# A change to a kernel

A Trainium2 kernel in raw Bass. Each change is traced through the code before it is run; then its result is given, and at the end why.

## The inputs

From the reference program:

~~~python
D_MODEL = 1024
BATCH = 1
SEQ = 2048
DEPTH = 1
CHUNK = 64
N_META = 16
Q_BLOCK = 128
MIX_WIDTH = D_MODEL
EPS = 1e-6
NEG = -1e30
DA_HEADS = 4
DA_WIDTH = MIX_WIDTH // 2
DA_V_DIM = DA_WIDTH // DA_HEADS
DA_HEAD_DIM = DA_V_DIM // 2
DA_QK = DA_HEADS * 2 * DA_HEAD_DIM
MLA_HEADS = 4
MLA_WIDTH = MIX_WIDTH - DA_WIDTH
MLA_V = MLA_WIDTH // MLA_HEADS
MLA_NOPE = 128
MLA_ROPE = 64
MLA_Q_RANK = D_MODEL // 4
MLA_KV_RANK = D_MODEL // 8
ROPE_THETA = 10000.0
IN_SIZES = (DA_QK, DA_QK, DA_WIDTH, MLA_Q_RANK, MLA_KV_RANK, MLA_ROPE)
IN_WIDTH = sum(IN_SIZES)
IN_SPLITS = tuple(int(s) for s in np.cumsum(IN_SIZES)[:-1])
D_FF = 4 * D_MODEL
kernel_name = "hymba_diffattn_mla_sandwich_block"
_drawn_inputs = setup_inputs
def setup_inputs(seed: int = 0) -> dict:
    key = jax.random.key(seed)
    ks = jax.random.split(key, 24)
    f32 = jnp.float32
    def nrm(k, shape, scale):
        return jax.random.normal(k, shape, f32) * scale
    def gain(k, shape):
        return 1.0 + 0.02 * jax.random.normal(k, shape, f32)
    return {
        "x": nrm(ks[0], (BATCH, SEQ, D_MODEL), 1.0),
        "meta_tokens": nrm(ks[1], (N_META, D_MODEL), 1.0),
        "g_attn_pre": gain(ks[2], (DEPTH, D_MODEL)),
        "w_in": nrm(ks[3], (DEPTH, D_MODEL, IN_WIDTH), D_MODEL ** -0.5),
        "da_lambda_q1": nrm(ks[4], (DEPTH, DA_HEAD_DIM), 0.1),
        "da_lambda_k1": nrm(ks[5], (DEPTH, DA_HEAD_DIM), 0.1),
        "da_lambda_q2": nrm(ks[6], (DEPTH, DA_HEAD_DIM), 0.1),
        "da_lambda_k2": nrm(ks[7], (DEPTH, DA_HEAD_DIM), 0.1),
        "g_da_sub": gain(ks[8], (DEPTH, DA_V_DIM)),
        "g_mla_q": gain(ks[9], (DEPTH, MLA_Q_RANK)),
        "w_mla_q_up": nrm(ks[10], (DEPTH, MLA_Q_RANK, MLA_HEADS * (MLA_NOPE + MLA_ROPE)), MLA_Q_RANK ** -0.5),
        "g_mla_kv": gain(ks[11], (DEPTH, MLA_KV_RANK)),
        "w_mla_kv_up": nrm(ks[12], (DEPTH, MLA_KV_RANK, MLA_HEADS * (MLA_NOPE + MLA_V)), MLA_KV_RANK ** -0.5),
        "w_o": nrm(ks[13], (DEPTH, MIX_WIDTH, D_MODEL), MIX_WIDTH ** -0.5),
        "g_attn_post": gain(ks[14], (DEPTH, D_MODEL)),
        "g_mlp_pre": gain(ks[15], (DEPTH, D_MODEL)),
        "w_ff1": nrm(ks[16], (DEPTH, D_MODEL, D_FF), D_MODEL ** -0.5),
        "w_ff2": nrm(ks[17], (DEPTH, D_FF, D_MODEL), D_FF ** -0.5),
        "g_mlp_post": gain(ks[18], (DEPTH, D_MODEL)),
    }
def setup_inputs(seed=0):
    import zlib
    import numpy as np
    out = dict(_drawn_inputs(seed))
    spreads = {}
    factors = {'g_da_sub': 26.389,
     'g_mla_q': 8.0,
     'g_mla_kv': 8.0,
     'g_attn_post': 10.396,
     'g_mlp_pre': 38.593,
     'g_mlp_post': 62.882,
     'da_lambda_k1': 4.626,
     'da_lambda_q2': 4.882}
    for name, (base, spread) in spreads.items():
        noise = np.random.default_rng([zlib.crc32(name.encode()), seed]).standard_normal(out[name].shape)
        drawn = base * np.exp(spread * noise) if base else spread * noise
        out[name] = __import__('jax').numpy.asarray(drawn.astype(out[name].dtype))
    for name, factor in factors.items():
        out[name] = (out[name] * factor).astype(out[name].dtype)
    return out
~~~

## The kernel

This version passes the check below. Parts that the changes do not touch are left out, as marked.

~~~python
import math
from contextlib import ExitStack
import numpy as np
import concourse.bass as bass
from concourse import mybir
F32 = mybir.dt.float32
F32R = mybir.dt.float32r
ALU = mybir.AluOpType
ACT = mybir.ActivationFunctionType
AX = mybir.AxisListType
P = 128
D = 1024
SEQ = 2048
META = 16
L = SEQ + META
CHUNK = 64
NT = SEQ // P
# ... lines 18 to 20 left out
LOWEST = -3.0e38
DA_H, DA_HD, DA_V = 4, 64, 128
MLA_H, NOPE, ROPE, MLA_V = 4, 128, 64, 128
QR, KVR = 256, 128
# ... lines 25 to 29 left out
DA_SCALE = DA_HD ** -0.5
MLA_SCALE = (NOPE + ROPE) ** -0.5
TOK_CHUNKS = [(0, META)] + [(META + 512 * i, 512) for i in range(SEQ // 512)]
LP = 2176
# ... lines 34 to 40 left out
def hold(engine, sem, value):
    engine.wait_ge(sem, value)
    engine.nop(nofuse=True)
def flat(ap):
    return ap.rearrange("a p n -> p (a n)")
def aligned(nc, ctx, name, shape, dt=F32, side="left"):
# ... lines 47 to 50 left out
class Memory:
# ... lines 52 to 56 left out
    def sb(self, name, shape, dt=F32):
        return aligned(self.nc, self.ctx, name, shape, dt)
    def ps(self, name, cols=512):
        return self.ctx.enter_context(self.nc.psum_tensor(name, [P, cols], F32))
    def sem(self, name):
        self.sems.append(self.nc.alloc_semaphore(name))
        return self.sems[-1]
# ... lines 64 to 89 left out
        for sem in self.stored:
            engine.wait_ge(sem, 32 * 2 * DA_W // P)
def in_proj(nc, io, scr, u_hi, u_lo, ident, g_col, eps, cv_w, up, shared):
    NM, NQ, FIRST, STEP = 2 * DA_W // P, len(EVEN_CHUNKS), 2, 2
# ... lines 94 to 97 left out
    with ExitStack() as ctx:
        mem = Memory(nc, ctx, io.used)
# ... lines 100 to 108 left out
        ps = [mem.ps(f"qk_ps{q}") for q in range(NQ - 1)] + [pt[0][:, 0:512]]
# ... lines 110 to 196 left out
        def _(act):
            def stats(n):
                v, rows = n % NX, TILES[n][1]
                act.wait_ge(x_loaded[v], 16 * (n // NX) + 16)
                act.activation(junk[0:rows, :], xt[0:rows, v, :], ACT.Square,
                               accum_out=ssq[0:rows, v:v + 1]).then_inc(ssq_ready, 1)
                act.wait_ge(ssq_ready, n + 1)
                act.activation(std[0:rows, v:v + 1], ssq[0:rows, v:v + 1], ACT.Sqrt,
                               bias=eps[0:rows, :], scale=1.0 / D).then_inc(std_ready, 1)
# ... lines 206 to 255 left out
        def _(dve):
            def scale(n):
# ... lines 258 to 359 left out
def cv_proj(nc, io, scr, u_hi, u_lo, ident, g_col, eps, cv_w, up, shared, ahead):
    W = CV_W
    NP = 4
    with ExitStack() as ctx:
        mem = Memory(nc, ctx, io.used)
# ... lines 365 to 376 left out
        ps = [mem.ps(f"cv_ps{i}") for i in range(2)]
# ... lines 378 to 430 left out
        def _(pool):
# ... lines 432 to 435 left out
            for k in range(QR // P):
                pool.tensor_scalar(up.q_raw[:, k], up.q_raw[:, k], up.g_q[:, k:k + 1], 1.0, ALU.mult, ALU.mult).then_inc(up.gained, 1)
            pool.wait_ge(up.kv_loaded, 16 * 3)
            for part in range(2):
                pool.tensor_scalar(up.kv_raw[:, part], up.kv_raw[:, part], up.g_kv[:, :], 1.0, ALU.mult, ALU.mult).then_inc(up.gained, 1)
        @stage.scalar
        def _(act):
# ... lines 443 to 451 left out
            def stats(n):
                rows = TILES[n][1]
                act.wait_ge(sums_ready, n + 1)
                act.activation(junk[0:rows, :], ps[n % 2][0:rows, 0:QR], ACT.Square,
                               accum_out=ssq[0:rows, n % 2, 0:1]).then_inc(ssq_ready, 1)
                act.wait_ge(ssq_ready, 2 * n + 1)
                act.activation(junk[0:rows, 0:KVR], ps[n % 2][0:rows, QR:QR + KVR], ACT.Square,
                               accum_out=ssq[0:rows, n % 2, 1:2]).then_inc(ssq_ready, 1)
                act.wait_ge(ssq_ready, 2 * n + 2)
                act.activation(std[0:rows, n % 2, 0:1], ssq[0:rows, n % 2, 0:1], ACT.Sqrt,
                               bias=eps[0:rows, :], scale=1.0 / QR)
                act.activation(std[0:rows, n % 2, 1:2], ssq[0:rows, n % 2, 1:2], ACT.Sqrt,
                               bias=eps[0:rows, :], scale=1.0 / KVR).then_inc(root_ready, 1)
# ... lines 465 to 484 left out
            for n in range(N):
# ... lines 486 to 489 left out
                act.activation(v_out[0:rows, n % 2], ps[m % 2][0:rows, :], ACT.Copy).then_inc(v_copied, 1)
        @stage.vector
        def _(dve):
# ... lines 493 to 497 left out
            def normalise(n):
# ... lines 499 to 502 left out
                dve.tensor_tensor(tmp[0:rows, u, 0], ps[u][0:rows, kr:kr + ROPE], trig[0:rows, u, 0], ALU.mult).then_inc(rot_ready, 1)
                dve.tensor_tensor(tmp[0:rows, u, 1], ps[u][0:rows, swapped:swapped + ROPE], trig[0:rows, u, 1],
                                  ALU.mult).then_inc(rot_ready, 1)
                dve.wait_ge(root_ready, n + 1)
                dve.reciprocal(rstd[0:rows, u], std[0:rows, u]).then_inc(rstd_ready, 1)
# ... lines 508 to 515 left out
                dve.tensor_scalar(cn[0:rows, u, QR:kr], ps[u][0:rows, QR:kr], rstd[0:rows, u, 1:2], None,
                                  ALU.mult).then_inc(cn_ready, 1)
# ... lines 518 to 585 left out
def load_latent_piece(sp, scr, up, q):
    for src, dst in ((scr.c_hi, up.c_hi), (scr.c_lo, up.c_lo)):
        sp.dma_start(f32(dst[:, :, 512 * q:512 * q + 512]), src[:, 0:QR // P, META + 512 * q:META + 512 * q + 512]).then_inc(up.c_loaded[q], 16)
# ... lines 589 to 620 left out
def mla_up(nc, io, scr, ident, up, ahead, shared):
    KQ = QR // P
    NPC = SEQ // 512
    with ExitStack() as ctx:
        mem = Memory(nc, ctx, io.used)
# ... lines 626 to 638 left out
        NB = 8
        ps = [mem.ps(f"mu_ps{i}") for i in range(NB)]
# ... lines 641 to 690 left out
        def _(sp):
# ... lines 692 to 701 left out
            for j, src in enumerate((io.lam_q1, io.lam_k1, io.lam_q2, io.lam_k2)):
                sp.dma_start(ahead.lam[:, j], src.broadcast_to([P, DA_HD])).then_inc(ahead.lam_loaded, 16)
# ... lines 704 to 718 left out
        def _(pool):
            for r, i in enumerate(ropes):
                dst = slot(pool, i)
                pool.wait_ge(rot_ready, 2 * r + 2)
                pool.tensor_tensor(dst, rot[:, r % 2, 0], rot[:, r % 2, 1], ALU.add).then_inc(taken["pool"], 1)
        @stage.scalar
        def _(act):
            act.wait_ge(up.gained, KQ)
            act.activation(w_hi[:, :, NQF:WQ], q_raw[:, :, NQF:WQ], ACT.Copy).then_inc(rope_w_hi, 1)
            for i, (kind, *_) in enumerate(jobs):
                if i in WO_AT:
                    part = WO_AT[i]
                    act.wait_ge(wo_loaded[part], 16)
                    if part:
                        act.preload_act_table_set("natural_log_exp_and_others")
                        act.wait_ge(sums_ready, jobs.index(("vo", 1, 1)) + 1)
# ... lines 735 to 743 left out
        def _(dve):
            dve.wait_ge(rope_w_hi, 1)
            dve.tensor_tensor(w_lo[:, :, NQF:WQ], q_raw[:, :, NQF:WQ], f32(w_hi[:, :, NQF:WQ]), ALU.subtract).then_inc(rope_w_lo, 1)
            for i, (kind, *args) in enumerate(jobs):
# ... lines 748 to 750 left out
                if kind in ("turn", "fold"):
                    hi, lo = folded(i)
                    dve.wait_ge(fold_hi_ready, folds.index(i) + 1)
                    dve.tensor_tensor(lo, at(i)[:, :], f32(hi), ALU.subtract).then_inc(taken["dve"], 1)
                elif kind == "rope":
                    r = ropes.index(i)
# ... lines 757 to 760 left out
                    for part in range(2):
                        dve.tensor_tensor(rot[:, r % 2, part], ps[(first_banks[i] + part) % NB][:, :],
                                          trig[:, part, cols(args[0])], ALU.mult).then_inc(rot_ready, 1)
# ... lines 764 to 768 left out
        def _(pe):
            def three(to, terms):
                steps = [(w, c, wi, ci) for w, c in terms for wi, ci in ((0, 0), (0, 1), (1, 0))]
                for n, (w, c, wi, ci) in enumerate(steps):
                    m = pe.matmul(to, w[wi], c[ci], start=n == 0, stop=n == len(steps) - 1)
                return m
            def made(job):
                pe.wait_ge(taken["dve"], taken_by[jobs.index(job)])
            for i, (kind, *args) in enumerate(jobs):
# ... lines 778 to 803 left out
                else:
# ... lines 805 to 812 left out
                    for part in range(2 if kind == "rope" else 1):
                        w0 = n * P if kind == "q" else NQF + part * NR + n * P
                        m = three(ps[(first_banks[i] + part) % NB][:, :],
                                  [((w_hi[:, k, w0:w0 + P], w_lo[:, k, w0:w0 + P]), (c_hi[:, k, cols(piece)], c_lo[:, k, cols(piece)]))
                                   for k in range(KQ)])
                m.then_inc(sums_ready, 1)
    return stage
UP_OUTS = 8
def row_chunks(i):
    width = META + P * (i + 1)
# ... lines 823 to 828 stand in the diff
def tiles_ahead(nc, mem, ctx, wide):
    ahead = Arrays()
    sb = lambda name, shape, dt: aligned(nc, ctx, f"ahead_{name}", shape, dt)
    ahead.keys = wide[:, :, 0:L]
    ahead.bias = sb("bias", [P, L], F32)
    ahead.q = sb("q", [P, 2, 2, 512], F32R)
    ahead.lam = sb("lam", [P, 4, DA_HD], F32)
# ... lines 836 to 845 left out
def load_q(sp, scr, ahead, h, g):
    for j, src in enumerate((scr.qk_hi, scr.qk_lo)):
        sp.dma_start(f32(ahead.q[64 * j:64 * j + 64, g % 2]),
                     by_component(src, h, slice(META + 512 * g, META + 512 * g + 512))).then_inc(ahead.q_loaded[g % 2], 16)
def load_first_keys(sp, scr, ahead, g):
    c0, n = KEY_PIECES[g]
    cols = slice(c0, c0 + n)
    for j, src in enumerate((scr.qk_hi, scr.qk_lo)):
        for half in range(2):
            sp.dma_start(f32(ahead.keys[half * 64:half * 64 + 64, j::2, cols]),
# ... lines 856 to 859 left out
def load_first_rest(sp, io, scr, ahead, g):
# ... lines 861 to 864 left out
    sp.dma_start(ahead.bias[:, back_cols], io.bias[0, :, back_cols]).then_inc(ahead.start_loaded[g], 16)
# ... lines 866 to 871 left out
class LatentStart:
    def __init__(self, nc, mem, ctx, da_ctx):
# ... lines 874 to 877 left out
        self.qs = right(ctx, "ml_qs", [P, 2, 3, 512], F32R)
        right(da_ctx, "da_second_rest", [P, 2 * L + -2 * L % P - 6 * 512])
        self.q_hi_ready, self.q_split = mem.sem("ml_q_hi_ready"), mem.sem("ml_q_split")
def attention(nc, io, scr, ident, ahead, latent):
    H = DA_H
    COMPS = 2
    NG = NT // 4
    scale = DA_SCALE
    with ExitStack() as ctx:
        mem = Memory(nc, ctx, io.used)
        keys = (ahead.keys, mem.sb("da_keys", [P, 4, LP], F32R)[:, :, 0:L])
        qs = ahead.q
        v = mem.sb("da_v", [P, NT, P])
        v_meta = mem.sb("da_v_meta", [META, P])
        bias = (ahead.bias, mem.sb("da_bias", [P, L]))
# ... lines 893 to 895 left out
        NTB = 3
        pT = mem.sb(f"da_pT", [P, NPT, 512])
        mx = mem.sb("da_mx", [P, 2, COMPS, 5])
        nmax = mem.sb("da_nmax", [P, 2, COMPS])
        nmax_all = mem.sb("da_nmax_all", [P, 5])
        total = mem.sb("da_total", [P, 2, COMPS])
# ... lines 902 to 909 stand in the diff
        lam_in, lam_loaded, lam_step = ahead.lam, ahead.lam_loaded, mem.sem("da_lam_step")
        lam_exp = mem.sem("da_lam_exp")
        keys_loaded = [mem.sem(f"da_keys_loaded{u}") for u in range(2)]
        bias_loaded = [mem.sem(f"da_bias_loaded{u}") for u in range(2)]
        v_loaded = [mem.sem(f"da_v_loaded{g}") for g in range(NG)]
# ... lines 915 to 927 stand in the diff
        KEY_LOADS = 4
        START_LOADS = 1 + KEY_LOADS
        Q_LOADS = 2
        def row(i, u):
            g = i // 4
            start = R0 + (GROUP0_W + R0 if g == 1 else 0)
            return rows[u ^ (g == 2)][:, i % 4, start:start + META + P * (i + 1)]
        def comp_row(i, c, u):
            return row(i, u) if c == 0 else second[:, i % 2, 0:META + P * (i + 1)]
        def row_steps(carried):
            phases, later = [], list(carried)
            for groups, *_ in PHASES:
                steps = []
                for n, (i, c, k0, w) in enumerate(chunks):
                    if i // 4 not in groups:
                        continue
                    steps += [("chunk", 0, n)]
                    later = [(left - 1, step) for left, step in later]
# ... lines 946 to 957 stand in the diff
        def first_chunk(i):
# ... lines 959 to 965 stand in the diff
            for p, rows_part in enumerate(row_steps(row_steps([])[1])[0]):
                _, turned, start, put_off = PHASES[p]
                lead_steps = products_of([(b + (p == 0), g) for b, g in PHASES[p - 1][1]])[-PHASES[p - 1][3]:]
                made, body_steps = products_of(turned), []
                turns = [("turn", b, g, t) for b, g in turned for t in range(tiles_of(g))]
                done = 0
                for at, turn in enumerate(turns):
                    body_steps.append(turn)
                    while done < min(at - 1, (at + 1) * (len(made) - put_off) // len(turns)):
                        body_steps.append(made[done])
                        done += 1
                total, passed = sum(cost(step) for step in rows_part), 0
                n_lead, n_body = len(lead_steps), len(body_steps)
                for at, step in enumerate(rows_part):
                    steps.append(step)
                    passed += cost(step)
                    part = passed / total
                    last = at == len(rows_part) - 1
                    while lead_steps and (last or part > start * (1 - (len(lead_steps) - 1) / n_lead)):
                        steps.append(lead_steps.pop(0))
                    while body_steps and (last or part > start + (1 - start) * (1 - len(body_steps) / n_body)):
# ... lines 987 to 989 left out
                        if kind == "turn" and t == [0] and any(
                                e[0] == "end" and e[2] - NT * e[1] == 4 * g + 3 - NT * back for e in rows_part[at + 1:]):
                            break
                        steps.append(body_steps.pop(0))
                steps += lead_steps + body_steps
            return steps
        def products_of(groups):
# ... lines 997 to 1003 stand in the diff
                if b in back and kind in handlers:
                    handlers[kind](h - b if b else h, *args, u=u ^ b, pair=None if b else pair)
        def heads(engine, handlers):
            walk(0, 0, 0, handlers, (0,))
            with engine.Fori(0, H // 2 - 1) as j:
                walk(2 * j + 1, j, 1, handlers)
                walk(2 * j + 2, j + 1, 0, handlers)
            walk(H - 1, H // 2 - 1, 1, handlers)
            walk(H, H // 2, 0, handlers, (1,))
        def key_cols(t):
            return (0, META) if t == 0 else (META + P * (t - 1), P)
# ... lines 1015 to 1025 left out
        def _(sp):
            def load_keys(h, u):
                for j, src in enumerate((scr.qk_hi, scr.qk_lo)):
                    for half in range(2):
                        sp.dma_start(f32(keys[u][half * 64:half * 64 + 64, j::2, :]),
                                     by_component(src, h + DA_H, slice(0, L))).then_inc(keys_loaded[u], 16)
            def load_bias(h, u):
                sp.dma_start(bias[u][:, :], flat(io.bias[ds(h, 1), :, :])).then_inc(bias_loaded[u], 16)
            def load_latent():
                for j, src in enumerate((scr.c_hi, scr.c_lo)):
                    sp.dma_start(f32(ahead.keys[:, 2 * j:2 * j + 2, :]), src[:, 2:4, :]).then_inc(ahead.latent_loaded, 16)
                sp.dma_start(ahead.bias[:, :], io.bias[DA_H, :, :]).then_inc(ahead.latent_loaded, 16)
            def load_v(h, g):
                cols = ds(h * P, P)
                sp.dma_start(v[:, 4 * g:4 * g + 4, :],
                             scr.v[META + 512 * g:META + 512 * g + 512, cols].rearrange("(t p) n -> p t n", p=P)).then_inc(v_loaded[g], 16)
                if g == 0:
                    sp.dma_start(v_meta[:, :], scr.v[0:META, cols]).then_inc(v_loaded[g], 16)
# ... lines 1044 to 1046 left out
            def scores_done(h, g):
                sp.wait_ge(scores_ready, NCH * h + sum(1 for i, *_ in chunks if i < 4 * (g + 1)))
            def head(h, pair, u):
# ... lines 1050 to 1065 left out
                else:
                    sp.wait_ge(scores_read, NCH * h)
# ... lines 1068 to 1093 left out
            for g in range(2, NG):
                sp.wait_ge(latent.q_split, 2 * g - 2)
                load_latent_q(sp, scr, ahead, 0, 0, 0, g)
            store(H - 1, 3)
        @stage.gpsimd
        def _(pool):
# ... lines 1100 to 1111 stand in the diff
                        act.wait_ge(lam_step, j + 1)
                        act.activation(lam[:, j:j + 1], lam[:, j:j + 1], ACT.Exp).then_inc(lam_exp, 1)
            def copy(h, g, t, **at):
                n = kt_base[g] + t
                c0 = P * first_tile(g, t)
                rows_of = key_cols(t)[1]
# ... lines 1118 to 1125 left out
            heads(act, {"exp": exp, "turn": copy, "out": out})
        @stage.vector
        def _(dve):
            def chunk(h, n, pair, u):
                i, c, k0, w = chunks[n]
                g = i // 4
                first_head = isinstance(h, int) and h == 0
                if first_head and n == first_chunk(4 * g):
                    dve.wait_ge(start_loaded[g], 16 * START_LOADS)
                elif n == 0:
                    dve.wait_ge(bias_loaded[u], 16 * (pair + u))
                if i % 4 == 0 and c == 0 and k0 == 0:
                    if g == 3:
                        dve.wait_ge(pT_ready, NKT * h + kt_base[2])
                    elif g != 1 and not first_head:
# ... lines 1141 to 1154 stand in the diff
            def lambda_sums():
                dve.wait_ge(lam_loaded, 64)
                for j in range(2):
                    dve.tensor_tensor_reduce(out=lam_in[:, 2 * j], in0=lam_in[:, 2 * j], in1=lam_in[:, 2 * j + 1], scale=1.0,
                                             scalar=0.0, op0=ALU.mult, op1=ALU.add, accum_out=lam[:, j:j + 1]).then_inc(lam_step, 1)
            def minus_lambda():
                dve.wait_ge(lam_exp, 2)
                dve.tensor_tensor(lam[:, 2:3], lam[:, 1:2], lam[:, 0:1], ALU.subtract).then_inc(lam_step, 1)
                dve.wait_ge(lam_step, 3)
                dve.tensor_scalar(lam[:, 3:4], lam[:, 2:3], -LAMBDA_INIT, None, ALU.add).then_inc(lam_step, 1)
                dve.wait_ge(lam_step, 4)
            def invert(h, i, u, **at):
                dve.wait_ge(exp_ready, NT * COMPS * h + COMPS * i + 1)
# ... lines 1168 to 1186 stand in the diff
            for g in range(2):
                dve.wait_ge(ahead.latent_q_loaded[g], 16 * 3)
                for part in range(2):
                    dve.tensor_copy(latent.qs[:, g, 2 * part], q_raw[:, g, part]).then_inc(latent.q_hi_ready, 1)
                dve.wait_ge(latent.q_hi_ready, 2 * g + 2)
                dve.tensor_tensor(latent.qs[:, g, 1], q_raw[:, g, 0], f32(latent.qs[:, g, 0]), ALU.subtract).then_inc(latent.q_split, 1)
                dve.tensor_tensor(latent.qs[lower, g, 2], q_raw[lower, g, 1], f32(latent.qs[lower, g, 2]),
                                  ALU.subtract).then_inc(latent.q_split, 1)
        @stage.tensor
        def _(pe):
            def scores(h, n, pair, u):
                i, c, k0, w = chunks[n]
                g, b = i // 4, i % 4
                first_head = isinstance(h, int) and h == 0
                if first_head and n == first_chunk(4 * g):
                    pe.wait_ge(start_loaded[g], 16 * START_LOADS)
                elif n == 0:
                    pe.wait_ge(keys_loaded[u], 16 * KEY_LOADS * (pair + u))
                if b == 0 and c == 0 and k0 == 0:
# ... lines 1206 to 1214 stand in the diff
                    pe.wait_ge(probs_ready, NT * h + 4 * g + 4)
                n, (k0, rows_of) = kt_base[g] + t, key_cols(t)
                if n >= NTB:
                    pe.wait_ge(copied, NKT * h + n - NTB + 1)
                elif not (isinstance(h, int) and h == 0):
                    pe.wait_ge(copied, NKT * (h - 1) + last_user(n, NTB) + 1)
                for b in range(first_tile(g, t), 4):
                    m = pe.transpose(ps_t[n % NTB][0:rows_of, P * b:P * b + P], row(4 * g + b, u)[:, k0:k0 + rows_of], ident[:, :])
# ... lines 1223 to 1237 left out
            heads(pe, {"chunk": scores, "turn": turn, "product": product})
    return stage
class MixStart:
    W_AHEAD = 4
    def __init__(self, nc, mem, ctx, wide, latent):
        right = lambda name, shape, dt=F32: aligned(nc, ctx, name, shape, dt, side="right")
        self.v_raw = right("ml_v_raw", [P, NT + 1, P])
        self.qs, self.o_out = latent.qs, latent.o_out
        self.q_hi_ready, self.q_split = latent.q_hi_ready, latent.q_split
        self.y = self.v_raw[:, 0:2 * KD].rearrange("p (u k) t -> p u k t", u=2)
        first = self.qs[:, :, :, :].rearrange("p a b n -> p (a b n)")
# ... lines 1249 to 1269 left out
def latent_attention(nc, io, scr, ident, work, ahead, mix):
    H = MLA_H
    NG = NT // 4
    scale = MLA_SCALE
    with ExitStack() as ctx:
        mem = Memory(nc, ctx, io.used)
        keys, rope_keys = ahead.keys[:, 0::2, :], ahead.keys[:, 1::2, :]
        qs, v_raw, o_out = mix.qs, mix.v_raw, mix.o_out
# ... lines 1278 to 1280 left out
        bias = ahead.bias
# ... lines 1282 to 1287 left out
        sq, y_rstd, ones = bias[:, 0:512], bias[:, 512:1024], bias[:, 1024:1024 + P]
        mx = mem.sb("ml_mx", [P, 2, 5])
        nmax = mem.sb("ml_nmax", [P, 2])
        nmax_all = mem.sb("ml_nmax_all", [P, 5])
        total = mem.sb("ml_total", [P, 2])
        inv = mem.sb("ml_inv", [P, 2])
        g_sub = mem.sb("ml_g_sub", [P, 2])
        NSB = 4
        ps_s = [mem.ps(f"ml_ps_s{i}") for i in range(NSB)]
        ps_t = [mem.ps(f"ml_ps_t{i}") for i in range(NTB)]
        ps_o = mem.ps("ml_ps_o")
# ... lines 1299 to 1303 left out
        scores_ready, scores_read = mem.sem("ml_scores_ready"), mem.sem("ml_scores_read")
        max_ready, exp_ready, inv_ready, probs_ready = (mem.sem(f"ml_{s}_ready") for s in ("max", "exp", "inv", "probs"))
# ... lines 1306 to 1310 left out
        chunks = [(i, k0, n) for i in range(NT) for k0, n in row_chunks(i)]
        NCH = len(chunks)
# ... lines 1313 to 1316 left out
        def row(i, u):
            g = i // 4
            start = R0 + (GROUP0_W + R0 if g == 1 else 0)
            return rows[u ^ (g == 2)][:, i % 4, start:start + META + P * (i + 1)]
        def row_steps(carried):
            phases, later = [], list(carried)
            for groups, *_ in PHASES:
                steps = []
                for n, (i, k0, w) in enumerate(chunks):
                    if i // 4 not in groups:
                        continue
                    steps += [("chunk", 0, n)] + SPLITS.get(n, [])
                    later = [(left - 1, step) for left, step in later]
                    steps += [step for left, step in later if left <= 0]
                    later = [(left, step) for left, step in later if left > 0]
                    if k0 + w == META + P * (i + 1):
                        steps += [step for _, step in later if step[2] - NT * step[1] < i]
                        later = [(left, step) for left, step in later if step[2] - NT * step[1] >= i]
                        later.append((1, ("exp", 0, i)))
# ... lines 1336 to 1346 left out
        def head_steps():
            steps = []
            for p, rows_part in enumerate(row_steps(row_steps([])[1])[0]):
# ... lines 1350 to 1359 left out
                total, passed = sum(cost(step) for step in rows_part), 0
# ... lines 1361 to 1378 left out
        SCALE_AFTER = 2
# ... lines 1380 to 1384 left out
        def heads(engine, handlers, last):
            walk(0, 0, 0, handlers, (0,))
            with engine.Fori(0, H // 2 - 1) as j:
                walk(2 * j + 1, j, 1, handlers)
                walk(2 * j + 2, j + 1, 0, handlers)
            walk(H - 1, H // 2 - 1, 1, handlers)
            walk(H, H // 2, 0, handlers | last, (1,))
        def first_head(h):
# ... lines 1393 to 1403 left out
        def _(sp):
# ... lines 1405 to 1427 left out
            for g in range(NG):
                sp.dma_start(v_raw[:, 4 * g:4 * g + 4, :],
                             scr.latent[META + 512 * g:META + 512 * g + 512, :].rearrange("(t p) n -> p t n", p=P)).then_inc(v_loaded[g], 16)
                if g == 0:
                    sp.dma_start(v_raw[0:META, NT, :], scr.latent[0:META, :]).then_inc(v_loaded[g], 16)
# ... lines 1433 to 1451 left out
        def _(pool):
            def scaled(h, i, u, **at):
                hold(pool, inv_ready, NT * h + i + 1)
                pool.tensor_scalar(row(i, u), row(i, u), inv[:, i % 2:i % 2 + 1], 1.0, ALU.mult, ALU.mult).then_inc(probs_ready, 1)
            heads(pool, {"scale": scaled}, {})
            pool.wait_ge(scores_read, NCH * H)
# ... lines 1458 to 1460 left out
            pool.tensor_scalar(g_sub[:, 1:2], g_sub[:, 0:1], 1.0 - LAMBDA_INIT, 1.0, ALU.mult, ALU.mult).then_inc(gain_made, 1)
            pool.wait_ge(gain_made, 1)
            for k in range(DA_H):
                pool.tensor_scalar(work[:, k], work[:, k], g_sub[:, 1:2], 1.0, ALU.mult, ALU.mult).then_inc(mix.w_gained, 1)
        @stage.scalar
        def _(act):
            def exp(h, i, u, **at):
                act.wait_ge(max_ready, NT * h + i + 1)
                act.activation(row(i, u), row(i, u), ACT.Exp, bias=nmax[:, i % 2:i % 2 + 1], scale=scale,
                               accum_out=total[:, i % 2:i % 2 + 1]).then_inc(exp_ready, 1)
# ... lines 1471 to 1485 left out
            def split_v(h, g, **at):
                if first_head(h):
                    act.wait_ge(v_loaded[g], 32 if g == 0 else 16)
                    act.activation(v_hi[:, 4 * g:4 * g + 4], v_raw[:, 4 * g:4 * g + 4], ACT.Copy).then_inc(v_hi_ready, 1)
                    if g == 0:
                        act.activation(v_hi[0:META, NT], v_raw[0:META, NT], ACT.Copy).then_inc(v_hi_ready, 1)
            def split_q(h, g, **at):
# ... lines 1493 to 1495 left out
                act.wait_ge(scores_ready, NCH * h + first_chunk(4 * g - 4) if g >= 2 else
                            NCH * (h - 1) + (first_chunk(4 * g + 12) if g == 0 else NCH))
                for part in range(2):
                    act.activation(qs[:, g % 2, 2 * part], q_raw[:, g % 2, part], ACT.Copy).then_inc(q_hi_ready, 1)
# ... lines 1500 to 1505 left out
            def last_high(h, g, t, **at):
                high(h, g, t, **at)
                if t == 2:
                    act.wait_ge(scores_ready, NCH * H)
# ... lines 1510 to 1512 left out
                if t == 6:
                    act.wait_ge(mix.mean_ready, 1)
                    act.activation(y_rstd, ps_s[0][:, :], ACT.Ln, bias=eps[:, :]).then_inc(mix.log_ready, 1)
                    act.wait_ge(mix.log_ready, 1)
                    act.activation(y_rstd, y_rstd, ACT.Exp, scale=-0.5).then_inc(mix.rstd_ready, 1)
# ... lines 1518 to 1525 left out
        def _(dve):
            def chunk(h, n, pair, u):
                i, k0, w = chunks[n]
# ... lines 1529 to 1536 left out
                nth = n - first_chunk(i)
                b0 = (NT - 1 - i) * P + k0
                hold(dve, scores_ready, NCH * h + n + 1)
                dve.tensor_tensor_reduce(out=row(i, u)[:, k0:k0 + w], in0=ps_s[n % NSB][:, 0:w],
                                         in1=bias[:, b0:b0 + w], scale=1.0, scalar=LOWEST,
                                         op0=ALU.add, op1=ALU.max,
                                         accum_out=mx[:, i % 2, nth:nth + 1]).then_inc(scores_read, 1)
                if k0 + w == META + P * (i + 1):
                    dve.wait_ge(scores_read, NCH * h + n + 1)
                    dve.tensor_scalar(nmax_all[:, 0:nth + 1], mx[:, i % 2, 0:nth + 1], -scale, None, ALU.mult, ALU.min,
                                      accum_out=nmax[:, i % 2:i % 2 + 1]).then_inc(max_ready, 1)
            def invert(h, i, u, **at):
                dve.wait_ge(exp_ready, NT * h + i + 1)
                if not (first_head(h) and i < 2):
                    dve.wait_ge(probs_ready, NT * h + i - 1)
                dve.reciprocal(inv[:, i % 2:i % 2 + 1], total[:, i % 2:i % 2 + 1]).then_inc(inv_ready, 1)
# ... lines 1553 to 1557 left out
            def split_v(h, g, **at):
                if first_head(h):
# ... lines 1560 to 1562 left out
                    if g == 0:
                        dve.tensor_tensor(v_lo[0:META, NT], v_raw[0:META, NT], f32(v_hi[0:META, NT]), ALU.subtract).then_inc(v_split, 1)
            def split_q(h, g, **at):
# ... lines 1566 to 1568 left out
                dve.tensor_tensor(qs[:, g % 2, 1], q_raw[:, g % 2, 0], f32(qs[:, g % 2, 0]), ALU.subtract).then_inc(q_split, 1)
                lower = slice(ROPE, 2 * ROPE)
                dve.tensor_tensor(qs[lower, g % 2, 2], q_raw[lower, g % 2, 1], f32(qs[lower, g % 2, 2]), ALU.subtract).then_inc(q_split, 1)
# ... lines 1572 to 1577 left out
            def last_low(h, g, t, **at):
                low(h, g, t, **at)
                if t == 7:
                    dve.wait_ge(mix.rstd_ready, 1)
                    dve.tensor_tensor(mix.y[:, 0, 0:DA_H], mix.y[:, 0, 0:DA_H], y_rstd.rearrange("p (f t) -> p f t", f=DA_H),
                                      ALU.mult).then_inc(mix.normed, 1)
# ... lines 1584 to 1591 left out
        def _(pe):
            def scores(h, n, pair, u):
                i, k0, w = chunks[n]
# ... lines 1595 to 1599 left out
                if not (first_head(h) and n < NSB):
                    pe.wait_ge(scores_read, NCH * h + n - NSB + 1)
# ... lines 1602 to 1733 left out
    at = n - first_of(g)
# ... lines 1735 to 1770 left out
def mix_out(nc, io, scr, work, ident, edge, ring, raw, early, mix):
    with ExitStack() as ctx:
        mem = Memory(nc, ctx, io.used)
# ... lines 1774 to 1798 left out
        def steps(engine, body):
# ... lines 1800 to 2059 left out
def mlp(nc, io, scr, ring, raw, early, wide, mixing):
# ... lines 2061 to 2063 left out
    with ExitStack() as ctx:
        mem = Memory(nc, ctx, io.used)
# ... lines 2066 to 2089 left out
        last_total, last_gained, last_put, last_stored = (mem.sem(f"ff_last_{s}") for s in ("total", "gained", "put", "stored"))
# ... lines 2091 to 2123 left out
        def nth(n, first=0):
# ... lines 2125 to 2264 left out
        def _(act):
# ... lines 2266 to 2291 left out
            def squares(n, names):
                u = n % 2
                act.wait_ge(mv_lo_ready, all_made)
                for name in names:
# ... lines 2296 to 2307 left out
                    act.activation(junk[:, PIECES.index(name), :], piece[name][u], ACT.Square,
                                   accum_out=sq[:, u, half, row:row + 1]).then_inc(sq_ready, 1)
# ... lines 2310 to 2365 left out
        def _(dve):
# ... lines 2367 to 2397 left out
            def add(name, n, a, b, ready):
# ... lines 2399 to 2406 left out
            def scale(n, names, r0, r1):
# ... lines 2408 to 2559 left out
     io.ident, io.trig_tm, io.trig_fm, io.bias) = ins
# ... lines 2561 to 2564 left out
        mem = Memory(nc, ctx, io.used)
# ... lines 2566 to 2660 left out
def constants():
# ... lines 2662 to 2669 left out
    bias = np.zeros((DA_H + 1, P, L), np.float32)
    for h in range(DA_H):
        slope = np.float32(2.0 ** (-8.0 * (h + 1) / DA_H))
        bias[h] = np.where(seen, -slope * dist / np.float32(DA_SCALE), np.float32(NEG))
    bias[DA_H] = np.where(seen, 0.0, NEG)
# ... lines 2675 to 2694 left out
~~~

## The check

Each version is built for the chip and then run in the instruction-level simulator with its race detector on. The run must end, and the outputs must be finite and agree with the reference within bounds. A version can fail by a data race, a semaphore race, a deadlock, NaN or inf, wrong values, a read of memory that it has not written, or a refusal by the build. The simulator fills memory that was never written with NaN and refuses most reads of bytes that still belong to an earlier tile.

## Change 1, to the kernel above

~~~diff
--- before.py
+++ after.py
@@ -823,6 +823,16 @@
     n = -(-width // 512)
     step = -(-width // n // 32) * 32
     return [(c, min(step, width - c)) for c in range(0, width, step)]
+def row_pieces(i):
+    width = META + P * (i + 1)
+    n = -(-width // 1024)
+    step = -(-width // n // 32) * 32
+    return [(c, min(step, width - c)) for c in range(0, width, step)]
+def bank_parts(w):
+    if w <= 512:
+        return 0, [(0, w)]
+    front = -(-w // 64) * 32
+    return 512 - front, [(0, front), (front, w - front)]
 GROUP0_W = META + 512
 KEY_PIECES = [(0, GROUP0_W)] + [(GROUP0_W + 512 * q, 512) for q in range(NT // 4 - 1)]
 AHEAD_WORDS = LP + 4 * 512 + 4 * DA_HD
@@ -902,8 +912,8 @@
         inv = mem.sb("da_inv", [P, 2, COMPS])
         inv2 = mem.sb("da_inv2", [P, 2])
         lam = mem.sb("da_lam", [P, 4])
-        NSB = 4
-        ps_s = [mem.ps(f"da_ps_s{i}") for i in range(NSB)]
+        NSB = 2
+        ps_s = [mem.ps(f"da_ps_s{i}", 1024) for i in range(NSB)]
         ps_t = [mem.ps(f"da_ps_t{i}") for i in range(NTB)]
         ps_o = mem.ps("da_ps_o")
         start_loaded, q_loaded = ahead.start_loaded, ahead.q_loaded
@@ -915,13 +925,14 @@
         scores_ready, scores_read = mem.sem("da_scores_ready"), mem.sem("da_scores_read")
         max_ready, exp_ready = mem.sem("da_max_ready"), mem.sem("da_exp_ready")
         inv_ready, first_scaled, probs_ready = (mem.sem(f"da_{s}") for s in ("inv_ready", "first_scaled", "probs_ready"))
-        inv2_step = mem.sem("da_inv2_step")
+        inv2_made, ratio_ready = mem.sem("da_inv2_made"), mem.sem("da_ratio_ready")
         pT_ready, pv_done = mem.sem(f"da_pT_ready"), mem.sem("da_pv_done")
         copied = mem.sem("da_copied")
         o_copied = mem.sem("da_o_copied")
         o_stored = ahead.o_stored
-        chunks = [(i, c, k0, n) for i in range(NT) for c in range(COMPS) for k0, n in row_chunks(i)]
+        chunks = [(i, c, k0, n) for i in range(NT) for c in range(COMPS) for k0, n in row_pieces(i)]
         NCH = len(chunks)
+        in_pieces = [(i, c) for i in range(NT) for c in range(COMPS) if len(row_pieces(i)) > 1]
         tiles_of = lambda g: 1 + 4 * (g + 1)
         NKT = sum(tiles_of(g) for g in range(NG))
         kt_base = [sum(tiles_of(a) for a in range(g)) for g in range(NG)]
@@ -946,12 +957,14 @@
                     steps += [step for left, step in later if left <= 0]
                     later = [(left, step) for left, step in later if left > 0]
                     if k0 + w == META + P * (i + 1):
-                        steps += [step for _, step in later if step[2] - NT * step[1] < i]
-                        later = [(left, step) for left, step in later if step[2] - NT * step[1] >= i]
+                        if c == COMPS - 1:
+                            steps += [step for _, step in later if step[2] - NT * step[1] < i]
+                            later = [(left, step) for left, step in later if step[2] - NT * step[1] >= i]
                         later.append((1, ("exp", 0, i, c)))
                         if c == 0:
                             later.append((SCALE_AFTER, ("scale", 0, i)))
                         if c == COMPS - 1:
+                            later.append((RATIO_AFTER, ("ratio", 0, i)))
                             later.append((END_AFTER, ("end", 0, i)))
                 phases.append(steps)
             return phases, [(left, (step[0], 1) + step[2:]) for left, step in later]
@@ -959,7 +972,7 @@
             return min(n for n, chunk in enumerate(chunks) if chunk[0] == i)
         def cost(step):
             if step[0] == "chunk":
-                return chunks[step[2]][3] + 60
+                return chunks[step[2]][3] + 120
             return META + P * (step[2] + 1) + 250 if step[0] == "end" else 0
         def head_steps():
             steps = []
@@ -997,7 +1010,7 @@
             return [("product" if t < tiles_of(g) else "out", b, g) + ((t,) if t < tiles_of(g) else ())
                     for b, g in groups for t in range(tiles_of(g) + 1)]
         PHASES = (((0, 1), ((1, 3),), 0.2, 7), ((2,), ((0, 0), (0, 1)), 0.15, 7), ((3,), ((0, 2),), 0.2, 7))
-        SCALE_AFTER, END_AFTER = 2, 5
+        SCALE_AFTER, RATIO_AFTER, END_AFTER = 1, 2, 3
         STEPS = head_steps()
         def walk(h, pair, u, handlers, back=(0, 1)):
             for kind, b, *args in STEPS:
@@ -1100,12 +1113,20 @@
             def scaled(h, i, u, **at):
                 hold(pool, inv_ready, NT * h + i + 1)
                 pool.tensor_scalar(row(i, u), row(i, u), inv[:, i % 2, 0:1], 1.0, ALU.mult, ALU.mult).then_inc(first_scaled, 1)
-            heads(pool, {"scale": scaled})
+            def ratio(h, i, **at):
+                if isinstance(h, int) and (h, i) == (0, 0):
+                    pool.wait_ge(lam_step, 4)
+                hold(pool, inv2_made, NT * h + i + 1)
+                pool.tensor_scalar(inv2[:, i % 2:i % 2 + 1], inv[:, i % 2, 1:2], lam[:, 3:4], 1.0, ALU.mult, ALU.mult).then_inc(ratio_ready, 1)
+            heads(pool, {"scale": scaled, "ratio": ratio})
         @stage.scalar
         def _(act):
             def exp(h, i, c, u, **at):
-                act.wait_ge(max_ready, NT * COMPS * h + COMPS * i + c + 1)
-                act.activation(comp_row(i, c, u), comp_row(i, c, u), ACT.Exp, bias=nmax[:, i % 2, c:c + 1], scale=scale,
+                if (i, c) in in_pieces:
+                    act.wait_ge(max_ready, len(in_pieces) * h + in_pieces.index((i, c)) + 1)
+                else:
+                    act.wait_ge(scores_read, NCH * h + [chunk[:2] for chunk in chunks].index((i, c)) + 1)
+                act.activation(comp_row(i, c, u), comp_row(i, c, u), ACT.Exp, bias=nmax[:, i % 2, c:c + 1], scale=-1.0,
                                accum_out=total[:, i % 2, c:c + 1]).then_inc(exp_ready, 1)
                 if isinstance(h, int) and (h, i, c) == (0, 0, 1):
                     for j in range(2):
@@ -1141,14 +1162,17 @@
                         dve.wait_ge(pT_ready, NKT * (h - 1) + (kt_base[3] if g == 0 else NKT))
                 nth = sum(1 for m in range(n) if chunks[m][:2] == (i, c))
                 b0 = (NT - 1 - i) * P + k0
+                if c == 1 and k0 == 0 and not (first_head and i < 2):
+                    dve.wait_ge(probs_ready, NT * h + i - 1)
+                least = mx[:, i % 2, c, nth:nth + 1] if (i, c) in in_pieces else nmax[:, i % 2, c:c + 1]
+                s0 = bank_parts(w)[0]
                 hold(dve, scores_ready, NCH * h + n + 1)
-                dve.tensor_tensor_reduce(out=comp_row(i, c, u)[:, k0:k0 + w], in0=ps_s[n % NSB][:, 0:w],
-                                         in1=bias[u][:, b0:b0 + w], scale=1.0, scalar=LOWEST,
-                                         op0=ALU.add, op1=ALU.max,
-                                         accum_out=mx[:, i % 2, c, nth:nth + 1]).then_inc(scores_read, 1)
-                if k0 + w == META + P * (i + 1):
+                dve.tensor_tensor_reduce(out=comp_row(i, c, u)[:, k0:k0 + w], in0=ps_s[n % NSB][:, s0:s0 + w],
+                                         in1=bias[u][:, b0:b0 + w], scale=-scale, scalar=-LOWEST,
+                                         op0=ALU.add, op1=ALU.min, accum_out=least).then_inc(scores_read, 1)
+                if k0 + w == META + P * (i + 1) and (i, c) in in_pieces:
                     dve.wait_ge(scores_read, NCH * h + n + 1)
-                    dve.tensor_scalar(nmax_all[:, 0:nth + 1], mx[:, i % 2, c, 0:nth + 1], -scale, None, ALU.mult, ALU.min,
+                    dve.tensor_scalar(nmax_all[:, 0:nth + 1], mx[:, i % 2, c, 0:nth + 1], 1.0, None, ALU.mult, ALU.min,
                                       accum_out=nmax[:, i % 2, c:c + 1]).then_inc(max_ready, 1)
                 if first_head and n == 1:
                     lambda_sums()
@@ -1168,19 +1192,17 @@
                 if not (isinstance(h, int) and h == 0 and i < 2):
                     dve.wait_ge(first_scaled, NT * h + i - 1)
                 dve.reciprocal(inv[:, i % 2, 0:1], total[:, i % 2, 0:1]).then_inc(inv_ready, 1)
-            def end(h, i, u, **at):
+            def invert_second(h, i, **at):
                 if isinstance(h, int) and (h, i) == (0, 0):
                     minus_lambda()
-                n = 2 * (NT * h + i)
                 dve.wait_ge(exp_ready, NT * COMPS * h + COMPS * (i + 1))
-                dve.reciprocal(inv[:, i % 2, 1:2], total[:, i % 2, 1:2]).then_inc(inv2_step, 1)
-                dve.wait_ge(inv2_step, n + 1)
-                dve.tensor_scalar(inv2[:, i % 2:i % 2 + 1], inv[:, i % 2, 1:2], lam[:, 3:4], None, ALU.mult).then_inc(inv2_step, 1)
-                dve.wait_ge(inv2_step, n + 2)
+                dve.reciprocal(inv[:, i % 2, 1:2], total[:, i % 2, 1:2]).then_inc(inv2_made, 1)
+            def end(h, i, u, **at):
                 dve.wait_ge(first_scaled, NT * h + i + 1)
+                dve.wait_ge(ratio_ready, NT * h + i + 1)
                 dve.scalar_tensor_tensor(out=row(i, u), in0=comp_row(i, 1, u), scalar=inv2[:, i % 2:i % 2 + 1], in1=row(i, u),
                                          op0=ALU.mult, op1=ALU.add).then_inc(probs_ready, 1)
-            heads(dve, {"chunk": chunk, "scale": invert, "end": end})
+            heads(dve, {"chunk": chunk, "scale": invert, "ratio": invert_second, "end": end})
             dve.wait_ge(probs_ready, NT * H)
             q_raw = f32(ahead.q[:, :, :, :])
             lower = slice(ROPE, 2 * ROPE)
@@ -1206,9 +1228,11 @@
                     pe.wait_ge(q_loaded[g % 2], 16 * Q_LOADS * (2 * h + g // 2 + 1))
                 if not (isinstance(h, int) and h == 0 and n < NSB):
                     pe.wait_ge(scores_read, NCH * h + n - NSB + 1)
-                for j in range(2):
-                    m = pe.matmul(ps_s[n % NSB][:, 0:w], qs[:, g % 2, c, P * b:P * b + P], keys[u][:, 2 * c + j, k0:k0 + w],
-                                  start=j == 0, stop=j == 1)
+                s0, parts = bank_parts(w)
+                for a, size in parts:
+                    for j in range(2):
+                        m = pe.matmul(ps_s[n % NSB][:, s0 + a:s0 + a + size], qs[:, g % 2, c, P * b:P * b + P],
+                                      keys[u][:, 2 * c + j, k0 + a:k0 + a + size], start=j == 0, stop=j == 1)
                 m.then_inc(scores_ready, 1)
             def turn(h, g, t, u, **at):
                 if t == 0:
~~~

### Trace

1. The diff, hunk by hunk.
 - `row_pieces` and `bank_parts` are new: score pieces up to 1024 columns and their split over two PSUM banks.
 - `NSB` goes from 4 to 2; each `ps_s` is 1024 columns.
 - `inv2_step` becomes `inv2_made` and `ratio_ready`. `chunks` uses `row_pieces`, and `in_pieces` lists the multi-piece rows.
 - `row_steps` flushes only at `c == COMPS - 1` and gains a "ratio" step. `cost` changes; the delays become 1, 2, 3.
 - Pool gains `ratio`, which writes `inv2`. ACT `exp` waits on `scores_read` or `max_ready` and uses `scale=-1.0`.
 - DVE `chunk` gains a `probs_ready` wait, a negated scale, min and a direct `nmax` write. `end` splits into `invert_second` and `end`.
 - PE `scores` loops over `bank_parts`.

2. Shapes. i=0: width 144, one piece. i=3: width 528, one piece; `front` = ceil(528/64)*32 = 288, s0 = 224, parts 288 and 240. Columns 224..511 lie in the first bank and 512..751 in the second. i=6: 912, one piece. i=7: 1040, n=2, step 544, pieces 544 and 496. i=14: 1936, step 992, pieces 992 and 944; 992 gives front 512, s0 0, remainder 480. i=15: 2064, n=3, step 704, pieces 704, 704 and 656. No part exceeds 512 or crosses a bank, and three columns of `mx` out of five suffice.

3. PSUM space: 2 tensors of 2 banks, 3 `ps_t`, 1 `ps_o`: eight banks, the old total. The DVE input spans two banks, and the Trainium skill (Advanced Engine Details and Errata) says trn2 allows one instruction to read multiple PSUM banks. `in1` is SBUF bias, so only one input is in PSUM.

4. Does the second part's start flag destroy the first part's accumulation? Each part runs j=0 and j=1 before the next, and the parts lie in different banks; the Trainium skill (PSUM) limits the clear to the one bank written. The increment sits on the last matmul, and matmuls complete in program order, so `scores_ready` covers both parts.

5. Slot reuse: PE chunk n waits `scores_read >= NCH*h + n - 1`, meaning chunk n-2 was read. n=2 waits for 1, n=3 for 2. At the next head, n=0 waits `NCH*h - 1`. PE then writes the other bank pair from the one DVE may be reading.

6. Arithmetic. The old row held s+b, and exp used bias -scale*max. The row now holds -scale*(s+b), provided `scale` multiplies the op0 result. Min from 3e38 gives -scale*max, and exp computes exp(-row + nmax): the same value. Masked columns hold about 1.25e29 and give exp of a huge negative, 0. For multi-piece rows the tensor_scalar multiplies by 1.0, so the scale is not applied twice. That `scale` acts on the result is not stated by the Trainium skill; the earlier calls used 1.0. This is a residual risk.

7. Step lists, early rows, running `row_steps`. After (0,c0): exp00 and scale0, left 1 each. After chunk (0,c1) both are emitted; exp01 (1), ratio0 (2), end0 (3) are appended. After (1,c0): exp01. After (1,c1): ratio0, exp10, scale1, then the flush emits end0. So end(i-2) always precedes chunk (i,c1).
 Is the new DVE wait `probs_ready >= NT*h + i - 1` then a deadlock? For i=2, h=0 it needs 1, and end0 is already issued. For i=0 of a later head it needs NT*h-1, i.e. end14 of the previous head, flushed at (15,c1). For i=1 it needs NT*h, and the carried end15 is flushed at (0,c1). All met by earlier steps.

8. Multi-piece rows, i=7: chunks (7,c0,p0), p1, (7,c1,p0), p1. The delays expire sooner or at the same row end. exp < scale < ratio < end is preserved, since each list is appended in that order and delays rise. Carried steps become b=1 and keep the order. The flush test still reads `step[2] - NT*step[1]`, which the ratio tuple fits.

9. ACT waits. A single-piece row waits `scores_read` at its chunk index + 1. In pieces, `max_ready` is incremented once per `in_pieces` entry, and the wait is `len(in_pieces)*h + index + 1`, the same count. For (7,0), index 0, it waits for 1. `exp_ready` still counts 32 per head in (i,c) order.

10. Reuse of small tiles. `nmax[i%2,c]` is now written by the chunk itself; might exp(i-2,c) still read it? DVE passed `exp_ready` for (i-2,0) in `invert` and for (i-2,1) in `invert_second`, both before chunk (i,c). `total[i%2]`: exp(i,·) waits on chunk (i,·), issued after end(i-2), which waited on `first_scaled` and `ratio_ready`; pool raises those only after `inv_ready` and `inv2_made` of i-2, so both reciprocals have read. `mx` is covered likewise through `max_ready` and `exp_ready`.

11. Pool `ratio` writes `inv2[i%2]`; end(i-2) read it. Chunk (i,c1) waited on end(i-2)'s `probs_ready` before `invert_second(i)` raised `inv2_made`, which pool holds on. In the other direction, `invert_second(i)` overwrites `inv[i%2,1]` only after end(i-2) waited on `ratio_ready`, so pool's read is finished. `inv[i%2,0]` keeps its `first_scaled` wait. The operands are SBUF [P,1] with a pointer scalar and immediate 1.0, the form `scaled` uses.

12. Lambda. `lambda_sums` runs at n==1, still chunk (0,c1). ACT exp(0,0,1) follows; `minus_lambda` moves to ratio(0,0), still after it. `lam_step` ends at 4; pool waits for 4 before reading `lam[:,3:4]`. The dropped `inv2_step` waits are replaced by the `inv2_made` hold and `ratio_ready`; `exp_ready` stays in `invert_second`, earlier on DVE than `end`.

13. `second[:, i%2]`: its overwrite by chunk (i,c1) follows the explicit `probs_ready` wait. Row regions keep their `pT_ready` waits, and the turns they need still lie in the same phases. The turn guard holds back t==0 while its "end" step lies ahead, so PE does not block before the step that frees it. First-head loads: row 4g+3 ends at 528+512g, the same extent as the loaded key pieces, so wider pieces read nothing unloaded.

14. Other readers of `chunks`, such as `scores_done`, count from the list. Some SP and turn lines are left out; no printed line still names `inv2_step`.

15. No printed access lacks order. The riskiest new access is the direct `nmax` write, closed by `dve.wait_ge(exp_ready, NT * COMPS * h + COMPS * (i + 1))` for c=1 and by the matching wait in `invert` for c=0. The remaining doubt is how `scale=-scale` applies in the reduce. The expected result is a pass.

Verdict before the run: it passes the check (chance of passing: 85 in 100).

### Result

The version passed the check. It also gave the right result on a Trainium2 chip.

## Why change 1 passed

A near version failed with a data race:

~~~text
RaceCondition: Single-core race (core 0)
WRITE(da_second) without proper synchronization with prior op READ(da_second) which is DVE instruction #298, but this WRITE is only synchronized with DVE instructions through #296.
[cut]
~~~

From that version to this one:

~~~diff
--- before.py
+++ after.py
@@ -1163,7 +1163,9 @@
                 nth = sum(1 for m in range(n) if chunks[m][:2] == (i, c))
                 b0 = (NT - 1 - i) * P + k0
-                hold(dve, scores_ready, NCH * h + n + 1)
+                if c == 1 and k0 == 0 and not (first_head and i < 2):
+                    dve.wait_ge(probs_ready, NT * h + i - 1)
                 least = mx[:, i % 2, c, nth:nth + 1] if (i, c) in in_pieces else nmax[:, i % 2, c:c + 1]
                 s0 = bank_parts(w)[0]
+                hold(dve, scores_ready, NCH * h + n + 1)
                 dve.tensor_tensor_reduce(out=comp_row(i, c, u)[:, k0:k0 + w], in0=ps_s[n % NSB][:, s0:s0 + w],
                                          in1=bias[u][:, b0:b0 + w], scale=-scale, scalar=-LOWEST,
~~~

It most easily breaks at `second[:, i % 2, ...]` (`da_second`). DVE chunk (i, 1) overwrites what `end` of row i-2 reads as `comp_row(i, 1, u)`, and both run on DVE.

In the kernel before the change, every row end ran `dve.wait_ge(scores_read, NCH * h + n + 1)`. The wait after chunk (i, 0) therefore followed `end`(i-2) and made its completion known before chunk (i, 1). Change 1 keeps that wait only for rows `in in_pieces`.

For a single-piece row other than row 0, `end`(i-2) is emitted after chunk (i-1, 1), which is chunk n-2. The `scores_ready` hold reaches back only there, through PE's `scores_read` wait of n - NSB + 1 = n - 1.

The near version lacks the `probs_ready` wait. Its message reports a WRITE of `da_second` after a READ by DVE #298, ordered only through #296. The likely pair is chunk (i, 1) against `end`(i-2). #296 would then be `invert_second`(i-2), known through `ratio_ready`.

`dve.wait_ge(probs_ready, NT * h + i - 1)` waits for exactly that `end`. The hold only moved below it.

The message sets the rule: between two DVE compute instructions, queue order is not completion. The Trainium skill (VectorE: DVE Perf Modes) supports it only for read-after-write. No chip run of the near version is shown.

The trace in hindsight. One detail of step 7 is false: `end14` is not flushed at (15,c1). Its delay of 3 runs out at the third piece of (15,c0), so it is emitted there, earlier than the step says, and the step's conclusion stands. Step 13 decides it: the overwrite of `second` "follows the explicit `probs_ready` wait". Step 7 supplies the order it needs: `end`(i-2) comes before chunk (i, 1), and the thresholds 1, NT*h - 1 and NT*h recount correctly.

Step 15 put the direct `nmax` write first in risk, while the near version's run shows `da_second` as the exposed access. The trace did not note that the per-row `scores_read` wait had protected it before.

The pass settles step 6's doubt that `scale=-scale` applies to the op0 result, with the chip's right result agreeing. Step 13's remark on `pT_ready` and the turns rested partly on left-out lines.

To carry over. When a change makes a per-row wait on the engine's own semaphore conditional, list the later overwrites on that engine whose earlier readers only that wait had shown complete, and check that each has another wait reaching past the reader.
